# A change to a kernel

A Trainium2 kernel in Tile. Each change is traced through the code before it is run; then its result is given, and at the end why.

## The inputs

From the reference program:

~~~python
D_MODEL = 1024
BATCH = 1
SEQ = 2048
DEPTH = 1
D_PLE = 256
D_MIX = 2 * D_MODEL
ATT_HEADS = 16
ATT_KV_HEADS = 2
ATT_HEAD_DIM = 64
ATT_WIDTH = ATT_HEADS * ATT_HEAD_DIM
ATT_KV_WIDTH = ATT_KV_HEADS * ATT_HEAD_DIM
WINDOW = 128
BLOCK = 128
ROPE_DIM = ATT_HEAD_DIM // 4
ROPE_THETA = 500000.0
GLA_WIDTH = D_MIX - ATT_WIDTH
GLA_HEADS = 4
GLA_V_DIM = GLA_WIDTH // GLA_HEADS
GLA_K_DIM = GLA_V_DIM // 2
GLA_QK_WIDTH = GLA_HEADS * GLA_K_DIM
GLA_GATE_RANK = 16
GLA_GATE_NORMALIZER = 16.0
GLA_CHUNK = 64
EPS = 1e-6
SPLITS = (ATT_WIDTH, ATT_KV_WIDTH, ATT_KV_WIDTH,
          GLA_QK_WIDTH, GLA_QK_WIDTH, GLA_WIDTH,
          GLA_GATE_RANK,
          ATT_WIDTH, GLA_WIDTH)
D_IN_PROJ = sum(SPLITS)
kernel_name = 'hymba_swa_sink_gla_ple_block'
_first_inputs = setup_inputs
_drawn_inputs = setup_inputs
def setup_inputs(seed: int = 0) -> dict:
    key = jax.random.key(seed)
    ks = jax.random.split(key, 16)
    nrm = lambda k, shape, scale: jax.random.normal(k, shape, jnp.float32) * scale
    x = nrm(ks[0], (BATCH, SEQ, D_MODEL), 1.0)
    p = nrm(ks[1], (DEPTH, BATCH, SEQ, D_PLE), 1.0)
    positions = jnp.broadcast_to(jnp.arange(SEQ, dtype=jnp.int32), (BATCH, SEQ))
    return {
        'x': x,
        'p': p,
        'positions': positions,
        'norm_mix': 1.0 + nrm(ks[2], (DEPTH, D_MODEL), 0.02),
        'w_in': nrm(ks[3], (DEPTH, D_MODEL, D_IN_PROJ), D_MODEL ** -0.5),
        'attn_sinks': nrm(ks[4], (DEPTH, ATT_HEADS), 0.5),
        'w_gate_up': nrm(ks[5], (DEPTH, GLA_GATE_RANK, GLA_QK_WIDTH), GLA_GATE_RANK ** -0.5),
        'b_gate': nrm(ks[6], (DEPTH, GLA_QK_WIDTH), 0.1),
        'gla_norm': 1.0 + nrm(ks[7], (DEPTH, GLA_V_DIM), 0.02),
        'w_out': nrm(ks[8], (DEPTH, D_MIX, D_MODEL), D_MIX ** -0.5),
        'ple_norm': 1.0 + nrm(ks[9], (DEPTH, D_MODEL), 0.02),
        'w_ple_gate': nrm(ks[10], (DEPTH, D_MODEL, D_MODEL), D_MODEL ** -0.5),
        'w_ple_proj': nrm(ks[11], (DEPTH, D_PLE, D_MODEL), D_PLE ** -0.5),
        'final_norm': 1.0 + nrm(ks[12], (D_MODEL,), 0.02),
    }
def setup_inputs(seed=0):
    import zlib
    import numpy as np
    out = dict(_first_inputs(seed))
    spreads = {}
    factors = {'norm_mix': 3.774,
     'attn_sinks': 8.0,
     'b_gate': 3.459,
     'gla_norm': 7.882,
     'ple_norm': 8.0,
     'final_norm': 2.89}
    for name, (base, spread) in spreads.items():
        noise = np.random.default_rng([zlib.crc32(name.encode()), seed]).standard_normal(out[name].shape)
        drawn = base * np.exp(spread * noise) if base else spread * noise
        out[name] = __import__('jax').numpy.asarray(drawn.astype(out[name].dtype))
    for name, factor in factors.items():
        out[name] = (out[name] * factor).astype(out[name].dtype)
    return out
def setup_inputs(seed=0):
    import zlib
    import numpy as np
    out = dict(_drawn_inputs(seed))
    spreads = {}
    factors = {'attn_sinks': 25.338,
     'gla_norm': 8.595,
     'ple_norm': 200.0,
     'final_norm': 24.174,
     'p': 3.599,
     'w_ple_gate': 5.126,
     'w_ple_proj': 3.595}
    for name, (base, spread) in spreads.items():
        noise = np.random.default_rng([zlib.crc32(name.encode()), seed]).standard_normal(out[name].shape)
        drawn = base * np.exp(spread * noise) if base else spread * noise
        out[name] = __import__('jax').numpy.asarray(drawn.astype(out[name].dtype))
    for name, factor in factors.items():
        out[name] = (out[name] * factor).astype(out[name].dtype)
    return out
~~~

## The kernel

This version passes the check below. Parts that the changes do not touch are left out, as marked.

~~~python
import math
from contextlib import ExitStack
import numpy as np
import concourse.bass as bass
import concourse.tile as tile
from concourse import mybir
from concourse.masks import make_identity
from concourse._compat import with_exitstack
F32 = mybir.dt.float32
F32R = mybir.dt.float32r
BF16 = mybir.dt.bfloat16
I32 = mybir.dt.int32
# ... lines 13 to 16 left out
P = 128
S = 2048
D = 1024
KD = D // P
NT = S // P
HT = NT // 2
HTOK = HT * P
DPLE = 256
# ... lines 25 to 31 left out
SW = 272
@with_exitstack
def hybrid_block_kernel(
    ctx: ExitStack,
    tc: tile.TileContext,
    x, p_in, pos, norm_mix, w_in, sinks, w_gate_up, b_gate, gla_norm,
    w_out, ple_norm, w_ple_gate, w_ple_proj, final_norm, out,
):
    nc = tc.nc
    act, dve, pool, pe = nc.scalar, nc.vector, nc.gpsimd, nc.tensor
    PSUM = bass.MemoryType.PSUM
    dram = ctx.enter_context(tc.tile_pool(name="dram", bufs=1, space=bass.MemoryType.DRAM))
    yts = [dram.tile([P, 16, P], F32, name=f"yts{t}") for t in range(NT)]
    hs = [dram.tile([P, D], F32, name=f"hs{t}") for t in range(NT)]
    cp = ctx.enter_context(tc.tile_pool(name="cp", bufs=1))
    psum = ctx.enter_context(tc.tile_pool(name="psum", bufs=2, space=PSUM))
    def pt(tag, shape=(P, 512), dtype=F32, bufs=2):
        return psum.tile(list(shape), dtype, name=tag, tag=tag, bufs=bufs)
    identr = cp.tile([P, P], F32R, name="identr")
    ident = identr.bitcast(F32)
    with tc.tile_pool(name="idp", bufs=1) as idp:
# ... lines 53 to 55 left out
    def split(h, l, src, eng=None):
        act.activation(h, src, AF.Copy)
        (eng or dve).tensor_tensor(l, src, h, op=ALU.subtract)
    def rms_scale(ss, n):
        r = small.tile([P, 1], F32, name="rms", tag="rms", bufs=4)
        pool.tensor_scalar(r, ss, 1.0 / n, EPS, op0=ALU.mult, op1=ALU.add)
        pool.tensor_tensor(r, r, mhalf, op=ALU.pow)
        return r
    small = ctx.enter_context(tc.tile_pool(name="small", bufs=2))
# ... lines 65 to 67 left out
    act.activation(warm, mhalf, AF.Square)
    def gemm(ps, lhs_h, lhs_l, rhs_h, rhs_l, nk):
        for k in range(nk):
            pe.matmul(ps, lhs_h(k), rhs_h(k), start=(k == 0), stop=False)
            pe.matmul(ps, lhs_h(k), rhs_l(k), start=False, stop=False)
            pe.matmul(ps, lhs_l(k), rhs_h(k), start=False, stop=(k == nk - 1))
    p2p = {}
# ... lines 75 to 88 stand in the diff
        eng.tensor_tensor(o, i0, i1, op=ALU.add)
# ... lines 90 to 124 stand in the diff
        kvp = kvs.enter_context(tc.tile_pool(name="kvp", bufs=1, side="right"))
        rawp = p1.enter_context(tc.tile_pool(name="rawp", bufs=3))
        wps = [p1.enter_context(tc.tile_pool(name=f"wp{i}", bufs=1)) for i in range(2)]
        up = p1.enter_context(tc.tile_pool(name="up", bufs=1))
        c1 = p1.enter_context(tc.tile_pool(name="c1", bufs=1))
        wk = p1.enter_context(tc.tile_pool(name="wk", bufs=1))
        uth = up.tile([P, KD, HTOK], F32R, name="uth")
        utl = up.tile([P, KD, HTOK], F32R, name="utl")
# ... lines 133 to 137 left out
        dall = c1.tile([P, 4, NT, 2], F32, name="dall")
# ... lines 139 to 141 left out
        def w2(name, dtype=F32, shape=(P, 512)):
            return wk.tile(list(shape), dtype, name=name, tag="w2", bufs=6)
        def w4(name, dtype=F32, shape=(P, 1024)):
            return wk.tile(list(shape), dtype, name=name, tag="w4", bufs=4)
        def w1(name, dtype=F32, shape=(P, 256)):
            return wk.tile(list(shape), dtype, name=name, tag="w1", bufs=8)
# ... lines 148 to 156 left out
        csC = c1.tile([P, NT, 16], F32, name="csC")
        csS = c1.tile([P, NT, 16], F32, name="csS")
        def constants():
# ... lines 160 to 170 left out
            nc.sync.dma_start(sk, sinks.partition_broadcast(P))
            dve.tensor_scalar_mul(nsk, sk, -1.0)
            with nc.allow_non_contiguous_dma(reason="small"):
                nc.sync.dma_start(bg, b_gate.rearrange("(h p) -> p h", p=P))
            nc.sync.dma_start(gn, gla_norm.partition_broadcast(P))
# ... lines 176 to 181 left out
            for i in range(4):
                sl = slice(32 * i, 32 * i + 16)
                if i % 2 == 0:
                    act.activation(wup[sl, :], wu0[sl, :], AF.Copy)
                else:
                    act.activation(wu1[sl, :], wu0[sl, :], AF.Copy)
                    dve.tensor_tensor(wup[sl, :], wu0[sl, :], wu1[sl, :], op=ALU.subtract)
            pos_f = wk.tile([16, P], F32, name="pos_f", tag="w1", bufs=8)
            dve.tensor_copy(pos_f, pos_i)
            pp = pt("t")
            pe.transpose(pp[:, 0:16], pos_f, ident[0:16, 0:16])
            post = wk.tile([P, 16], F32, name="post", tag="w1", bufs=8)
            dve.tensor_copy(post, pp[:, 0:16])
            NF = 8
            ra_t = kvp.tile([P, 16, NT, NF], F32, name="ra_t", tag="pq", bufs=1)
            ki = w2("ki", I32, (P, NT, NF))
            if True:
# ... lines 199 to 202 left out
                dve.tensor_tensor(ang, fr, post.unsqueeze(2).broadcast_to([P, NT, NF]), op=ALU.mult)
                dve.tensor_scalar_mul(tmp, ang, 1.0 / (2 * math.pi))
# ... lines 205 to 210 left out
                dve.tensor_tensor(kl, kf, kh, op=ALU.subtract)
                c_1 = 6.28125
                c_2 = float(np.float32(round((2 * math.pi - c_1) * 2.0 ** 20) / 2.0 ** 20))
                c_3 = 2 * math.pi - c_1 - c_2
                dve.scalar_tensor_tensor(r, kh, -c_1, ang, op0=ALU.mult, op1=ALU.add)
                dve.scalar_tensor_tensor(r, kl, -c_1, r, op0=ALU.mult, op1=ALU.add)
                dve.scalar_tensor_tensor(r, kh, -c_2, r, op0=ALU.mult, op1=ALU.add)
                dve.scalar_tensor_tensor(r, kl, -c_2, r, op0=ALU.mult, op1=ALU.add)
                dve.scalar_tensor_tensor(r, kf, -c_3, r, op0=ALU.mult, op1=ALU.add)
                PI = float(np.nextafter(np.float32(math.pi), np.float32(0)))
# ... lines 221 to 224 left out
                dve.tensor_tensor(tmp, sh, sh, op=ALU.mult)
                for j in range(2):
                    dve.tensor_scalar(csC[:, :, 8 * j:8 * j + 8], tmp, -2.0, 1.0, op0=ALU.mult, op1=ALU.add)
                dve.tensor_scalar_mul(csS[:, :, 0:8], sn, -1.0)
                dve.tensor_copy(csS[:, :, 8:16], sn)
        def rope(q, nh, t):
            cb = csC[:, t, :].unsqueeze(1).broadcast_to([P, nh, 16])
            s0 = csS[:, t, 0:8].unsqueeze(1).broadcast_to([P, nh, 8])
            s1 = csS[:, t, 8:16].unsqueeze(1).broadcast_to([P, nh, 8])
            a = wk.tile([P, 4, 16], F32, name="ra", tag="ra", bufs=1)[:, 0:nh, :]
            b = wk.tile([P, 4, 16], F32, name="rb", tag="rb", bufs=1)[:, 0:nh, :]
            dve.tensor_tensor(a, q[:, :, 0:16], cb, op=ALU.mult)
            dve.tensor_tensor(b[:, :, 0:8], q[:, :, 8:16], s0, op=ALU.mult)
            dve.tensor_tensor(b[:, :, 8:16], q[:, :, 0:8], s1, op=ALU.mult)
# ... lines 239 to 259 stand in the diff
            gemm(ps[:, 0:n], lambda k: uth[:, k, ts_], lambda k: utl[:, k, ts_],
                 lambda k: w[0][:, k, c0:c0 + n], lambda k: w[1][:, k, c0:c0 + n], KD)
        def tr_gemm(ps, w, c0, q):
            ts_ = slice(q * 512, q * 512 + 512)
            gemm(ps, lambda k: w[0][:, k, c0:c0 + P], lambda k: w[1][:, k, c0:c0 + P],
                 lambda k: uth[:, k, ts_], lambda k: utl[:, k, ts_], KD)
        chains = []
        def tick():
            for c in list(chains):
                if next(c, True):
                    chains.remove(c)
        def spawn(c):
            chains.append(c)
        nm = c1.tile([P, D], F32, name="nm")
        xts = {}
        def u_load(half, lt):
            t = half * HT + lt
            if t not in xts:
                xts[t] = w4("xt")
                nc.sync.dma_start(xts[t], x[t * P:(t + 1) * P, :])
            return xts[t]
        def u_norm(half, lt):
            t = half * HT + lt
            xt = u_load(half, lt)
            junk = w2("junk", BF16, (P, 1024))
            ss = small.tile([P, 1], F32, name="ss", tag="ss", bufs=4)
            act.activation(junk, xt, AF.Square, accum_out=ss)
            rs = rms_scale(ss, D)
            xts[t] = (xt, rs)
        def u_scale(half, lt):
            xt, rs = xts[half * HT + lt]
            for sl in ((slice(0, 512), slice(512, 1024)) if half + lt == 0 else (slice(0, 1024),)):
                dve.scalar_tensor_tensor(xt[:, sl], xt[:, sl], rs, nm[:, sl], op0=ALU.mult, op1=ALU.mult)
        def u_tr(half, lt):
            xt, _ = xts.pop(half * HT + lt)
            for g in range(2):
                tp = pt("t")
                for j in range(4):
                    pe.transpose(tp[:, j * P:(j + 1) * P], xt[:, (4 * g + j) * P:(4 * g + j + 1) * P], ident)
                split(uth[:, 4 * g:4 * g + 4, lt * P:(lt + 1) * P],
                      utl[:, 4 * g:4 * g + 4, lt * P:(lt + 1) * P],
                      tp.rearrange("p (k n) -> p k n", k=4))
        vraw_prev = [None]
        def carry_kv():
            act.activation(kT[:, :, :, 0:P], kT[:, :, :, HT * P:(HT + 1) * P], AF.Copy)
            act.activation(vs[:, 0], vs[:, HT], AF.Copy)
        def section_a(half, lt, w):
            t = half * HT + lt
            ps = pt("acc")
            tok_gemm(ps, w, lt, 0, SW)
            ks = w1("ks", shape=(P, 2, 64))
            act.activation(ks, ps[:, 0:128].rearrange("p (h d) -> p h d", h=2), AF.Copy, scale=0.125)
# ... lines 312 to 315 left out
            yield
            rope(ks, 2, t)
            kst = w2("kst", F32R, (P, 2, 192))
            act.activation(kst[:, :, 0:64], ks, AF.Copy)
            pool.tensor_copy(kst[:, :, 128:192], kst[:, :, 0:64])
            dve.tensor_tensor(kst[:, :, 64:128], ks, kst[:, :, 0:64], op=ALU.subtract)
            split(vs[:, lt + 1, :, 0, :], vs[:, lt + 1, :, 1, :], vr, pool)
            if t > 0:
                dv = w1("dv", shape=(P, 2, 64))
                pool.tensor_tensor(dv, vr, vraw_prev[0], op=ALU.subtract)
# ... lines 326 to 336 left out
            tp = pt("t", dtype=F32R)
# ... lines 338 to 353 left out
        def att_tile(half, g, wq, lt, szas):
# ... lines 355 to 364 left out
            tp = pt("t", dtype=F32R)
# ... lines 366 to 397 left out
            tp = pt("t")
# ... lines 399 to 457 left out
        def v_block(wv, vt, lt):
            if lt % 4 == 0:
                vt[lt // 4] = w4("v", shape=(P, 4, 256))
            ps = pt("acc")
            tok_gemm(ps, wv, lt, 0, 256)
            act.activation(vt[lt // 4][:, lt % 4, :], ps[:, 0:256], AF.Copy)
# ... lines 464 to 467 left out
        def gla_prep(lt, qks, vt):
# ... lines 469 to 471 left out
            tp = pt("t")
            pe.transpose(tp[:, P:256], ki, ident)
            pe.matmul(tp[:, 0:P], ki, qd, start=True, stop=True)
            kt = w1("kt", F32R, (P, 2, P))
            split(kt[:, 0], kt[:, 1], tp[:, P:256])
            at = w1("at", F32R, (P, 2, P))
            atf = wk.tile([P, P], F32, name="atf", tag="atf", bufs=2)
            dve.tensor_tensor(atf, tp[:, 0:P], pmask, op=ALU.mult)
            split(at[:, 0], at[:, 1], atf, pool)
            qq = w1("qq", F32R, (P, 2, P))
            split(qq[:, 0], qq[:, 1], qd, pool)
            vv = w2("vv", F32R, (P, 2, 256))
            split(vv[:, 0], vv[:, 1], vt[lt // 4][:, l2, :])
            return kt, at, qq, vv
        def gla_tile(half, h, wz, lt, ops):
            t = half * HT + lt
            if t > 0:
                sd = w1("sd")
                dve.tensor_scalar(sd, st[:, h, :], dall[:, h, t - 1, 1:2], dall[:, h, t, 0:1],
                                  op0=ALU.mult, op1=ALU.mult)
                sh = w2("sh", F32R, (P, 2, 256))
                split(sh[:, 0], sh[:, 1], sd)
            yield
            kt, at, qq, vv = ops[lt]
            ps = pt("acc")
# ... lines 497 to 499 left out
            dve.scalar_tensor_tensor(m, m, 1.0, ps[:, 0:256], op0=ALU.add, op1=ALU.mult)
            pool.tensor_tensor(m, m, gn, op=ALU.mult)
            pk = pt("o")
# ... lines 503 to 507 left out
            po = pt("o")
# ... lines 509 to 512 left out
            ss = small.tile([P, 1], F32, name="ss", tag="ss", bufs=4)
            act.activation(y, po[:, 0:256], AF.Square, accum_out=ss)
            rs = rms_scale(ss, 256)
            dve.scalar_tensor_tensor(y, po[:, 0:256], rs, m, op0=ALU.mult, op1=ALU.mult)
            yield
            yield
            tq = pt("t")
            for j in range(2):
                pe.transpose(tq[:, j * P:(j + 1) * P], y[:, j * P:(j + 1) * P], ident)
            oy = w1("oyg", shape=(P, 2, P))
            act.activation(oy, tq[:, 0:256].rearrange("p (a n) -> p a n", a=2), AF.Copy)
            nc.sync.dma_start(yts[t][:, 8 + 2 * h:10 + 2 * h, :], oy)
        def run_chain(c):
# ... lines 526 to 531 stand in the diff
        nc.sync.dma_start(nm, norm_mix.partition_broadcast(P))
        pos_i = wk.tile([16, P], I32, name="pos_i", tag="w1", bufs=8)
        nc.sync.dma_start(pos_i, pos.rearrange("(t p) -> t p", p=P))
        u_load(0, 1)
# ... lines 536 to 542 left out
        u_scale(0, 2)
        u_tr(0, 1)
        def qk_weights(i):
            return load_w([(C_GQ + 128 * i, 128), (C_GK + 128 * i, 128)])
# ... lines 547 to 552 stand in the diff
                if half + s_ + 3 < HT:
                    u_norm(half, half + s_ + 3)
                    u_scale(half, half + s_ + 3)
                if half + s_ + 2 < HT:
                    u_tr(half, half + s_ + 2)
                if s_ < HT:
                    a = section_a(half, s_, wA)
                    next(a)
                    if half == 0 and s_ == 0:
                        constants()
                    tick()
                    spawn(a)
                if s_ == HT - 1:
                    wqk = qk_weights(0)
                if s_ == HT:
                    gla_gates(half, 0, 0, gates)
                if s_ >= LAG:
                    v_block(wv, vt, s_ - LAG)
                    tick()
            for i in range(4):
                if i > 0:
# ... lines 574 to 576 left out
                    for lt in range(HT):
                        if lt == 4:
                            gla_gates(half, i, 0, gates)
                        v_block(wv, vt, lt)
# ... lines 581 to 591 stand in the diff
                    for j in range(2):
                        qk_block(wqk, qks, gates, sub, j)
                        tick()
                qk_sub(0)
# ... lines 596 to 621 left out
                            za_block(wz, szas, j // 2, j % 2)
                            tick()
                        else:
                            run_chain(att_tile(half, g, wq, j, szas))
# ... lines 626 to 727 stand in the diff
                for j in range(2):
                    y = x2("y")
                    nc.sync.dma_start(y, yts[t + i][:, KD * ps_ + 4 * j:KD * ps_ + 4 * j + 4, :])
                    A.append(y)
            return A
        def load_x(ps_, t):
# ... lines 734 to 755 stand in the diff
                    act.activation(q[2 * i + n], q[2 * i + n], AF.Copy, scale=rs)
# ... lines 757 to 763 stand in the diff
                        dve.tensor_tensor(o, tp.rearrange("p (k n) -> p k n", k=4),
                                          pn[:, 4 * n:4 * n + 4].unsqueeze(2).broadcast_to([P, 4, P]), op=ALU.mult)
                        nc.sync.dma_start(hts[t + i][:, 4 * n:4 * n + 4, :], o)
            return transposes
        def load_h(t):
            A = []
            for i in range(2):
                for n in range(2):
                    y = x2("hT")
                    nc.sync.dma_start(y, hts[t + i][:, 4 * n:4 * n + 4, :])
# ... lines 774 to 912 stand in the diff
    import concourse.bacc as _bacc
    import concourse.tile as _tile
    from concourse import mybir as _mybir
    from concourse.bass_utils import run_bass_kernel_spmd as _run
    shapes = {"x": (S, D), "p": (S, DPLE), "positions": (S,), "norm_mix": (D,), "w_in": (D, DIN),
              "attn_sinks": (16,), "w_gate_up": (16, 512), "b_gate": (512,), "gla_norm": (256,),
              "w_out": (2 * D, D), "ple_norm": (D,), "w_ple_gate": (D, D), "w_ple_proj": (DPLE, D),
              "final_norm": (D,)}
    nc = _bacc.Bacc("TRN2", target_bir_lowering=False, num_devices=1)
    arrays, args = {}, []
    for name in _INS:
        a = np.ascontiguousarray(inputs[name]).reshape(shapes[name])
        arrays[f"in_{name}"] = a
        args.append(nc.dram_tensor(f"in_{name}", a.shape, _mybir.dt.from_np(a.dtype), kind="ExternalInput").ap())
    args.append(nc.dram_tensor("out_0", (S, D), _mybir.dt.float32, kind="ExternalOutput").ap())
# ... lines 928 to 930 left out
    return np.asarray(r.results[0]["out_0"]).reshape(1, S, D)
~~~

## The check

Each version is built for the chip and then run in the instruction-level simulator with its race detector on. The run must end, and the outputs must be finite and agree with the reference within bounds. A version can fail by a data race, a semaphore race, a deadlock, NaN or inf, wrong values, a read of memory that it has not written, or a refusal by the build. The simulator fills memory that was never written with NaN and refuses most reads of bytes that still belong to an earlier tile. Tile gives a tile its slot at its first write; tiles of one tag take their slots in the order in which the code first writes them, while other ready work may be reordered; a deadlock over slots is found when the kernel is built.

## Change 1, to the kernel above

~~~diff
--- before.py
+++ after.py
@@ -75,14 +75,11 @@
     NS = [slice(0, 512), slice(512, 1024)]
     hts = [dram.tile([P, KD, P], F32, name=f"hts{t}") for t in range(NT)]
     hp = [dram.tile([P, D], F32, name=f"hp{t}") for t in range(NT)]
-    def x4(name, shape=(P, D), dtype=F32, left=False):
-        if left:
-            return p2p["xpl"].tile(list(shape), dtype, name=name, tag="x4l", bufs=2)
-        return p2p["xpr"].tile(list(shape), dtype, name=name, tag="x4r", bufs=3)
+    tds = [dram.tile([P, 7, 2, 4, 512], F32, name=f"td{i}") for i in range(3)]
     def x2(name, shape=(P, 4, P), dtype=F32):
-        return p2p["xpb"].tile(list(shape), dtype, name=name, tag="x2", bufs=24)
-    def f2(name, shape=(P, 512), dtype=F32):
-        return p2p["fp"].tile(list(shape), dtype, name=name, tag="f2", bufs=8)
+        return p2p["xpb"].tile(list(shape), dtype, name=name, tag="x2", bufs=17)
+    def x2b(name, shape=(P, 512), dtype=F32):
+        return p2p["xpb"].tile(list(shape), dtype, name=name, tag="x2b", bufs=10)
     def diff(eng, o, i0, i1):
         eng.tensor_tensor(o, i0, i1, op=ALU.subtract)
     def add(eng, o, i0, i1):
@@ -90,35 +87,14 @@
     pn = small.tile([P, KD], F32, name="pn", tag="pn", bufs=1)
     with nc.allow_non_contiguous_dma(reason="small"):
         nc.sync.dma_start(pn, ple_norm.rearrange("(k p) -> p k", p=P))
-    def t_prep(src, k, out):
-        first = k == 0
-        raw = []
-        for kk in (k, k + 4):
-            r = x4("raw2", left=k % 2 == 1)
-            nc.sync.dma_start(r, src[kk * P:(kk + 1) * P, :])
-            raw.append(r)
-        r0, r1 = raw
-        pool_ = p2p["tpr" if first else "tpb"]
-        th, tl = [pool_.tile([P, 7, 512], F32R, name=f"t{c}", tag="T", bufs=2 if first else 6) for c in "hl"]
-        tm = x4("tm", (P, 2, 512))
-        out.append((th, tl))
-        yield
-        diff(dve, tm[:, 0], r0[:, NS[1]], r0[:, NS[0]])
-        split(th[:, 0], tl[:, 0], r0[:, NS[0]], dve)
-        yield
-        split(th[:, 1:3], tl[:, 1:3], r1.rearrange("p (a n) -> p a n", a=2), pool)
-        yield
-        split(th[:, 4], tl[:, 4], tm[:, 0], dve)
-        diff(dve, tm[:, 1], r1[:, NS[1]], tm[:, 0])
-        yield
-        split(th[:, 5], tl[:, 5], tm[:, 1], dve)
-        diff(dve, tm[:, 0], r1[:, NS[0]], tm[:, 1])
-        yield
-        diff(dve, tm[:, 1], r1[:, NS[1]], r0[:, NS[1]])
-        split(th[:, 6], tl[:, 6], tm[:, 1], pool)
-        yield
-        split(th[:, 3], tl[:, 3], tm[:, 0], pool)
-        yield
+    ORDER = (0, 4, 1, 6, 5, 2, 3)
+    srcs = [w_out[0:D, :], w_out[D:2 * D, :], w_ple_gate]
+    def load_T(ps_, which, T):
+        for i in which:
+            T[i] = p2p["tpr" if i in ORDER[:2] else "tpb"].tile(
+                [P, 2, 4, 512], F32R, name=f"T{i}", tag="T", bufs=2 if i in ORDER[:2] else 5)
+            for k in range(4):
+                nc.sync.dma_start(T[i][:, :, k, :].bitcast(F32), tds[ps_][:, i, :, k, :])
     p2r = ctx.enter_context(ExitStack())
     with ExitStack() as p1:
         kvs = p1.enter_context(ExitStack())
@@ -239,21 +215,34 @@
             dve.tensor_tensor(q[:, :, 0:16], a, b, op=ALU.add)
         w_v = w_in.rearrange("(k p) c -> p k c", p=P)
         slot = [0]
+        wds = {}
         def load_w(cols, fast=False):
             n = sum(c[1] for c in cols)
             wp = wps[slot[0] % 2]
             slot[0] += 1
             wh = wp.tile([P, KD, SW], F32R, name="wh", tag="wh")
             wl = wp.tile([P, KD, SW], F32R, name="wl", tag="wl")
+            key = tuple(cols)
+            saved = wds.get(key)
+            if saved is None:
+                wds[key] = dram.tile([P, 2, KD, n], F32, name=f"wd{len(wds)}")
             for k0 in range(0, KD, 2):
+                ks_ = slice(k0, k0 + 2)
+                if saved is not None:
+                    nc.sync.dma_start(wh[:, ks_, 0:n].bitcast(F32), saved[:, 0, ks_, :])
+                    nc.sync.dma_start(wl[:, ks_, 0:n].bitcast(F32), saved[:, 1, ks_, :])
+                    continue
                 raw = rawp.tile([P, 2, SW], F32, name="raw", tag="raw")
                 o = 0
                 for c0, m in cols:
-                    nc.sync.dma_start(raw[:, :, o:o + m], w_v[:, k0:k0 + 2, c0:c0 + m])
+                    nc.sync.dma_start(raw[:, :, o:o + m], w_v[:, ks_, c0:c0 + m])
                     o += m
-                act.activation(wh[:, k0:k0 + 2, 0:n], raw[:, :, 0:n], AF.Copy)
+                act.activation(wh[:, ks_, 0:n], raw[:, :, 0:n], AF.Copy)
                 eng = dve if fast and k0 % 4 == 0 else pool
-                eng.tensor_tensor(wl[:, k0:k0 + 2, 0:n], raw[:, :, 0:n], wh[:, k0:k0 + 2, 0:n], op=ALU.subtract)
+                eng.tensor_tensor(wl[:, ks_, 0:n], raw[:, :, 0:n], wh[:, ks_, 0:n], op=ALU.subtract)
+            if saved is None:
+                for i, part in enumerate((wh, wl)):
+                    nc.sync.dma_start(wds[key][:, i], part[:, :, 0:n].bitcast(F32))
             return wh, wl
         def tok_gemm(ps, w, lt, c0, n):
             ts_ = slice(lt * P, lt * P + P)
@@ -526,6 +515,35 @@
             next(c)
             tick()
             spawn(c)
+        def right_operands():
+            units = [(ps_, k, c) for ps_ in range(3) for k in range(4) for c in range(4)]
+            def piece(name, dtype=F32):
+                return rawp.tile([P, 2 * SW], dtype, name=name, tag="raw")[:, 0:512].rearrange("p (b n) -> p b n", b=4)
+            def load(ps_, k, c):
+                r = piece("rb")
+                for i, (kk, a) in enumerate(((0, 1), (0, 0), (1, 0), (1, 1))):
+                    nc.sync.dma_start(r[:, i], srcs[ps_][(k + 4 * kk) * P:(k + 4 * kk + 1) * P,
+                                                         512 * a + c * P:512 * a + c * P + P])
+                return r
+            r = load(*units[0])
+            yield
+            for n, (ps_, k, c) in enumerate(units):
+                tm = piece("tm")
+                diff(dve, tm[:, 1], r[:, 0], r[:, 1])
+                diff(dve, tm[:, 2], r[:, 3], tm[:, 1])
+                diff(dve, tm[:, 0], r[:, 2], tm[:, 2])
+                diff(dve, tm[:, 3], r[:, 3], r[:, 0])
+                for src, i0, m in ((r[:, 1:4], 0, 3), (tm, 3, 4)):
+                    h = piece("th", F32R)[:, 0:m]
+                    act.activation(h, src, AF.Copy)
+                    pool.tensor_tensor(src.bitcast(F32R), src, h, op=ALU.subtract)
+                    for j, part in enumerate((h.bitcast(F32), src)):
+                        nc.sync.dma_start(tds[ps_][:, i0:i0 + m, j, k, c * P:(c + 1) * P], part)
+                    if i0 == 0:
+                        yield
+                if n + 1 < len(units):
+                    r = load(*units[n + 1])
+                yield
         A_COLS = [(C_AK, 256), (C_GL, 16)]
         LAG = 1
         u_load(0, 0)
@@ -547,6 +565,7 @@
         for half in range(2):
             if half > 0:
                 carry_kv()
+                spawn(right_operands())
             wv = load_w([(C_GV, 256)])
             vt, gates = {}, {}
             for s_ in range(HT + LAG):
@@ -581,11 +600,9 @@
                         tick()
                 if half == 1 and i == 3:
                     kvs.close()
-                    for name in ("tpr", "xpr"):
-                        p2p[name] = p2r.enter_context(
-                            tc.tile_pool(name=name, bufs=1, side="right", reuse_waits="tile"))
-                    T0 = []
-                    spawn(t_prep(w_out[0:D, :], 0, T0))
+                    p2p["tpr"] = p2r.enter_context(tc.tile_pool(name="tpr", bufs=1, side="right", reuse_waits="tile"))
+                    T = [None] * 7
+                    load_T(0, ORDER[:2], T)
                 wz = load_w([(C_ZG + 256 * i, 256)])
                 qks = {}
                 def qk_sub(sub):
@@ -626,102 +643,52 @@
         while chains:
             tick()
     with ExitStack() as p2:
-        for name in ("xpl", "xpb", "tpb", "fp", "fs"):
+        for name in ("xpb", "tpb", "fs"):
             p2p[name] = p2.enter_context(tc.tile_pool(name=name, bufs=1, reuse_waits="tile"))
         fs = p2p["fs"]
-        def combos(A, gs=(0, 1)):
-            C = [[None] * 7 for _ in gs]
-            B = [[a[:, 2 * g:2 * g + 2, :] for a in A] for g in gs]
-            ss = [fs.tile([P, 2, P], F32, name="s", tag="fs", bufs=2) for g in gs]
-            def operand(i, j, src, eng):
-                C[j][i] = x2(f"c{i}", (P, 2, 2, P), F32R)
-                split(C[j][i][:, 0], C[j][i][:, 1], src, eng)
-            for step in range(7):
-                for j, s in enumerate(ss):
-                    a11, a12, a21, a22 = B[j]
-                    if step == 0:
-                        operand(0, j, a11, dve)
-                        add(dve, s, a21, a22)
-                        diff(pool, a21, a11, a21)
-                    elif step == 1:
-                        operand(1, j, a12, pool)
-                    elif step == 2:
-                        operand(4, j, s, dve)
-                        diff(dve, s, s, a11)
-                    elif step == 3:
-                        operand(5, j, s, dve)
-                    elif step == 4:
-                        diff(dve, s, a12, s)
-                        operand(2, j, s, dve)
-                    elif step == 5:
-                        operand(6, j, a21, pool)
+        load_T(0, ORDER[2:], T)
+        def combos(As):
+            Cs = [[None] * 7 for _ in As]
+            ss = [x2("s1") for _ in As]
+            for i in ORDER:
+                for C, (a11, a12, a21, a22), s_ in zip(Cs, As, ss):
+                    if i == 4:
+                        add(dve, s_, a21, a22)
+                    elif i == 6:
+                        diff(dve, a21, a11, a21)
+                    elif i == 5:
+                        diff(dve, s_, s_, a11)
+                    elif i == 2:
+                        diff(dve, s_, a12, s_)
+                    src = {0: a11, 4: s_, 1: a12, 6: a21, 5: s_, 2: s_, 3: a22}[i]
+                    C[i] = p2p["xpb"].tile([P, 2, 4, P], F32R, name=f"c{i}", tag="c", bufs=8)
+                    split(C[i][:, 0], C[i][:, 1], src)
+            return Cs
+        def prod(ps, C, T, i, sl=slice(0, 512), first=True):
+            t, c = T[i], C[i]
+            more = not first
+            for k in range(4):
+                pe.matmul(ps, c[:, 0, k, :], t[:, 0, k, sl], start=(first and k == 0), stop=False, skip_group_check=more)
+                pe.matmul(ps, c[:, 0, k, :], t[:, 1, k, sl], start=False, stop=False, skip_group_check=more)
+                pe.matmul(ps, c[:, 1, k, :], t[:, 0, k, sl], start=False, stop=(k == 3), skip_group_check=more)
+        def products(Cs, T, after, last=None):
+            banks = [{} for _ in Cs]
+            two = len(Cs) > 1
+            for i in ORDER:
+                if i == 6 and two:
+                    sw = psum.tile([P, 2, 512], F32, name="sw", tag="s", bufs=1)
+                for n, C in enumerate(Cs):
+                    if i == 3 and last:
+                        last(n, C)
+                        continue
+                    below = {1: 0, 2: 4, 3: 6}.get(i)
+                    if below is None:
+                        ps = sw[:, n] if i == 6 and two else pt("acc" if i in (0, 6) or two and i == 5 else "o")
                     else:
-                        operand(3, j, a22, pool)
-            return C
-        def prod(ps, C, T, i, k, sl=slice(0, 512)):
-            th, tl = T[k]
-            c = C[k // 2][i]
-            j = k % 2
-            pe.matmul(ps, c[:, 0, j, :], th[:, i, sl], start=(k == 0), stop=False)
-            pe.matmul(ps, c[:, 0, j, :], tl[:, i, sl], start=False, stop=False)
-            pe.matmul(ps, c[:, 1, j, :], th[:, i, sl], start=False, stop=(k == 3))
-        def products(C, T, q, wide, fresh, hook=None, halves=False):
-            q11, q12, q21, q22 = q
-            order = (0, 1, 5, 4, 2, 6, 3) if fresh else (0, 5, 6, 4, 1, 2, 3)
-            if wide:
-                sw = psum.tile([P, 2, 512], F32, name="sw", tag="s", bufs=1)
-                bank = [pt("acc"), pt("acc"), pt("o"), pt("o"), sw[:, 0], sw[:, 1], pt("t")]
-                bank = dict(zip(order, bank))
-                for k in range(4):
-                    for i in order if k == 3 else (0, 1, 4, 5, 2, 6, 3):
-                        prod(bank[i], C, T, i, k)
-                def get(i):
-                    return bank[i]
-            else:
-                def get(i):
-                    ps = pt(("acc", "o")[order.index(i) % 2])
-                    for k in range(4):
-                        prod(ps, C, T, i, k)
-                    return ps
-            if fresh:
-                act.activation(q11, get(0), AF.Copy)
-                ps = get(1)
-                add(dve, q21, q11, get(5))
-                add(dve, q11, q11, ps)
-                add(dve, q22, q21, get(4))
-                hook(0)
-                add(dve, q12, q22, get(2))
-                hook(1)
-                ps = get(6)
-                add(dve, q22, q22, ps)
-                add(dve, q21, q21, ps)
-                hook(2)
-                if halves:
-                    for sl, tag in ((slice(0, 256), "acc"), (slice(256, 512), "o")):
-                        ps = pt(tag)
-                        for k in range(4):
-                            prod(ps[:, 0:256], C, T, 3, k, sl)
-                        add(dve, q21[:, sl], q21[:, sl], ps[:, 0:256])
-                else:
-                    add(dve, q21, q21, get(3))
-                hook(3)
-                return
-            p1, u, v = f2("p1"), f2("u"), f2("v")
-            act.activation(p1, get(0), AF.Copy)
-            add(pool, q11, q11, p1)
-            add(dve, u, p1, get(5))
-            add(pool, q12, q12, u)
-            add(dve, v, u, get(6))
-            add(pool, q22, q22, v)
-            add(pool, q21, q21, v)
-            if hook:
-                hook()
-            ps = get(4)
-            add(dve, q12, q12, ps)
-            add(dve, q22, q22, ps)
-            add(dve, q11, q11, get(1))
-            add(dve, q12, q12, get(2))
-            add(dve, q21, q21, get(3))
+                        ps = banks[n][below]
+                    prod(ps, C, T, i, first=below is None)
+                    banks[n][i] = ps
+                    after(i, n, ps)
         def load_y(ps_, t):
             A = []
             for i in range(2):
@@ -734,22 +701,46 @@
             q = []
             for i in range(2):
                 for ns in NS:
-                    xt = x2("xt2", (P, 512))
+                    xt = x2b("xt2")
                     nc.sync.dma_start(xt, hp[t + i][:, ns] if ps_ else x[(t + i) * P:(t + i + 1) * P, ns])
                     q.append(xt)
             return q
-        def out_pair(ps_, t, C, q, T, wide, hook):
-            products(C, T, q, wide, False, hook)
-            for i in range(2):
-                for n in range(2):
-                    nc.sync.dma_start((hs if ps_ else hp)[t + i][:, NS[n]], q[2 * i + n])
+        def out_block(ps_, prs, Cs, qs, T, posts):
+            us = [x2("u", (P, 512)) for _ in prs]
+            dst = (hp, hs)[ps_]
+            def store(n, i, j):
+                nc.sync.dma_start(dst[2 * prs[n] + i][:, NS[j]], qs[n][2 * i + j])
+            def after(i, n, ps):
+                q11, q12, q21, q22 = qs[n]
+                u = us[n]
+                if i == 0:
+                    act.activation(u, ps, AF.Copy)
+                elif i in (4, 6):
+                    add(dve, q22, q22, ps)
+                elif i == 1:
+                    add(dve, q11, q11, ps)
+                    store(n, 0, 0)
+                elif i == 5:
+                    add(dve, u, u, ps)
+                    add(dve, q12, q12, u)
+                    add(dve, q22, q22, u)
+                    store(n, 1, 1)
+                    add(dve, q21, q21, u)
+                elif i == 2:
+                    add(dve, q12, q12, ps)
+                    store(n, 0, 1)
+                elif i == 3:
+                    add(dve, q21, q21, ps)
+                    store(n, 1, 0)
+                if i in (1, 6) and n == 0 and posts:
+                    posts.pop(0)()
+            products(Cs, T, after)
         def norm_pair(t, q):
-            hT = [f2("hTo", (P, 4, P)) for _ in q]
             for i in range(2):
                 ss = small.tile([P, 2], F32, name="ssh", tag="ssh", bufs=4)
                 for n in range(2):
-                    act.activation(hT[2 * i + n].rearrange("p k n -> p (k n)"), q[2 * i + n], AF.Square,
-                                   accum_out=ss[:, n:n + 1])
+                    junk = fs.tile([P, 512], BF16, name="junk", tag="junk", bufs=1)
+                    act.activation(junk, q[2 * i + n], AF.Square, accum_out=ss[:, n:n + 1])
                 pool.tensor_tensor(ss[:, 0:1], ss[:, 0:1], ss[:, 1:2], op=ALU.add)
                 rs = rms_scale(ss[:, 0:1], D)
                 for n in range(2):
@@ -757,7 +748,7 @@
             def transposes():
                 for i in range(2):
                     for n in range(2):
-                        o = hT[2 * i + n]
+                        o = x2("hTo", (P, 4, P))
                         tp = pt("t")
                         for j in range(4):
                             pe.transpose(tp[:, j * P:(j + 1) * P], q[2 * i + n][:, j * P:(j + 1) * P], ident)
@@ -774,139 +765,162 @@
                     A.append(y)
             return A
         def load_r(t):
-            pTs = load_p(t)
             hr = []
-            for i in range(2):
-                for ns in NS:
-                    h = x2("hr", (P, 512))
-                    nc.sync.dma_start(h, hs[t + i][:, ns])
-                    hr.append(h)
-            return hr, pTs
+            for ns in NS:
+                h = x2("hr", (P, 512))
+                nc.sync.dma_start(h, hs[t][:, ns])
+                hr.append(h)
+            return hr
         def load_p(t):
-            pi = x2("pi", (P, 2, DPLE))
-            nc.sync.dma_start(pi, p_in[t * P:(t + 2) * P, :].rearrange("(i p) c -> p i c", p=P))
-            pTs = []
-            for i in range(2):
-                pT = fs.tile([P, 2, 2, P], F32R, name="pT", tag="pT", bufs=3)
-                tp = pt("t")
-                for j in range(2):
-                    pe.transpose(tp[:, j * P:(j + 1) * P], pi[:, i, j * P:(j + 1) * P], ident)
-                split(pT[:, 0], pT[:, 1], tp[:, 0:256].rearrange("p (k n) -> p k n", k=2))
-                pTs.append(pT)
-            return pTs
+            pi = x2("pi", (P, DPLE))
+            nc.sync.dma_start(pi, p_in[t * P:(t + 1) * P, :])
+            pT = fs.tile([P, 2, 2, P], F32R, name="pT", tag="pT", bufs=2)
+            tp = pt("t")
+            for j in range(2):
+                pe.transpose(tp[:, j * P:(j + 1) * P], pi[:, j * P:(j + 1) * P], ident)
+            split(pT[:, 0], pT[:, 1], tp[:, 0:256].rearrange("p (k n) -> p k n", k=2))
+            return pT
         def proj(pT, pp=None):
             if pp is None:
                 pp = psum.tile([P, 2, 512], F32, name="pp", tag="s", bufs=1)
                 pp = [pp[:, 0], pp[:, 1]]
-            for ps, ns in zip(pp, NS):
+            for n, ps in enumerate(pp):
                 for k in range(2):
-                    pe.matmul(ps, pT[:, 0, k, :], wq_[k][0][:, ns], start=(k == 0), stop=False)
-                    pe.matmul(ps, pT[:, 0, k, :], wq_[k][1][:, ns], start=False, stop=False)
-                    pe.matmul(ps, pT[:, 1, k, :], wq_[k][0][:, ns], start=False, stop=(k == 1))
+                    pe.matmul(ps, pT[:, 0, k, :], wq_[k][n][0], start=(k == 0), stop=False)
+                    pe.matmul(ps, pT[:, 0, k, :], wq_[k][n][1], start=False, stop=False)
+                    pe.matmul(ps, pT[:, 1, k, :], wq_[k][n][0], start=False, stop=(k == 1))
             return pp
-        def gate_pair(t, C, hr, pTs, T, wide, fn, post):
-            q = [f2(f"q{i}") for i in range(4)]
-            last = t + 2 == NT
-            pps = {}
-            sums = [small.tile([P, 3], F32, name="s2", tag="s2", bufs=4) for _ in range(2)]
-            def gated(i, n, sl=slice(0, 512), c=None):
-                o = q[2 * i + n][:, sl]
-                c = n if c is None else c
+        def gate_block(prs, Cs, T, posts):
+            two = len(prs) > 1
+            last = prs[-1] == NP - 1
+            qs = [[x2(f"q{i}", (P, 512)) for i in range(4)] for _ in prs]
+            hrs, pTs = {}, {}
+            def gated(n, i, j, pps, sums, sl=slice(0, 512), c=None):
+                o = qs[n][2 * i + j][:, sl]
+                c = j if c is None else c
                 act.activation(o, o, AF.Sigmoid)
-                dve.tensor_tensor(o, o, pps[i][n][:, sl], op=ALU.mult)
-                add(dve if last else pool, o, o, hr[2 * i + n][:, sl])
+                dve.tensor_tensor(o, o, pps[j][:, sl], op=ALU.mult)
+                add(dve if last else pool, o, o, hrs[n, i][j][:, sl])
                 junk = fs.tile([P, 512], BF16, name="junk", tag="junk", bufs=1)
-                act.activation(junk[:, sl], o, AF.Square, accum_out=sums[i][:, c:c + 1])
-            def finish(i):
-                s2 = sums[i]
+                act.activation(junk[:, sl], o, AF.Square, accum_out=sums[:, c:c + 1])
+            def finish(n, i, s2):
                 add(dve, s2[:, 0:1], s2[:, 0:1], s2[:, 1:2])
                 if i and last:
                     add(dve, s2[:, 0:1], s2[:, 0:1], s2[:, 2:3])
                 rs2 = rms_scale(s2[:, 0:1], D)
-                for n, ns in enumerate(NS):
-                    o = q[2 * i + n]
+                t = 2 * prs[n] + i
+                for j, ns in enumerate(NS):
+                    o = qs[n][2 * i + j]
                     if last and not i:
                         act.activation(o, o, AF.Copy, scale=rs2)
-                        pool.tensor_tensor(o, o, fn[:, ns], op=ALU.mult)
+                        pool.tensor_tensor(o, o, fn[j], op=ALU.mult)
                     else:
-                        dve.scalar_tensor_tensor(o, o, rs2, fn[:, ns], op0=ALU.mult, op1=ALU.mult)
-                    nc.sync.dma_start(out[(t + i) * P:(t + i + 1) * P, ns], o)
-            def hook(step):
-                if step == 0:
-                    if post:
-                        post()
-                    pps[0] = proj(pTs[0])
+                        dve.scalar_tensor_tensor(o, o, rs2, fn[j], op0=ALU.mult, op1=ALU.mult)
+                    nc.sync.dma_start(out[t * P:(t + 1) * P, ns], o)
+            def sums():
+                return small.tile([P, 3], F32, name="s2", tag="s2", bufs=4)
+            def banks():
+                return [pt("t"), pt("t")] if two else None
+            def after(i, n, ps):
+                q11, q12, q21, q22 = qs[n]
+                if i == 0:
+                    act.activation(q21, ps, AF.Copy)
+                elif i == 4:
+                    act.activation(q22, ps, AF.Copy)
+                elif i == 1:
+                    act.activation(q11, ps, AF.Copy)
+                elif i == 6:
+                    add(dve, q22, q22, ps)
+                elif i == 5:
+                    add(dve, q21, q21, ps)
+                    add(dve, q22, q22, q21)
+                elif i == 2:
+                    add(dve, q12, q21, ps)
+                    s2 = sums()
+                    pps = proj(pTs[n, 0], banks())
+                    gated(n, 0, 0, pps, s2)
+                    gated(n, 0, 1, pps, s2)
                     if last:
-                        pps[1] = proj(pTs[1], [pt("t"), pt("t")])
-                elif step == 1:
-                    gated(0, 0)
-                    gated(0, 1)
-                    if not last:
-                        finish(0)
-                elif step == 2:
-                    if last:
-                        gated(1, 1)
-                elif last:
-                    gated(1, 0, slice(0, 256))
-                    gated(1, 0, slice(256, 512), 2)
-                    finish(0)
-                    finish(1)
-                else:
-                    pps[1] = proj(pTs[1])
-                    gated(1, 1)
-                    gated(1, 0)
-                    finish(1)
-            products(C, T, q, wide, True, hook, last)
+                        state["s"] = s2
+                        state["p"] = proj(pTs[n, 1], [pt("t"), pt("t")])
+                        state["s1"] = sums()
+                        gated(n, 1, 1, state["p"], state["s1"])
+                    else:
+                        finish(n, 0, s2)
+                elif i == 3:
+                    add(dve, q21, q21, ps)
+                    s2 = sums()
+                    pps = proj(pTs[n, 1], banks())
+                    gated(n, 1, 1, pps, s2)
+                    gated(n, 1, 0, pps, s2)
+                    finish(n, 1, s2)
+                if i in (1, 6) and n == 0 and posts:
+                    posts.pop(0)()
+                    if not posts and two:
+                        load_wq()
+                if i == (5 if two else 6):
+                    for h in range(1 if two else 2):
+                        pTs[n, h] = load_p(2 * prs[n] + h)
+                        hrs[n, h] = load_r(2 * prs[n] + h)
+                if i == 2 and two:
+                    pTs[n, 1] = load_p(2 * prs[n] + 1)
+                    hrs[n, 1] = load_r(2 * prs[n] + 1)
+            state = {}
+            def halves(n, C):
+                q21 = qs[n][2]
+                b6 = state["b6"]
+                add(dve, q21, q21, b6)
+                for sl, tag in ((slice(0, 256), "acc"), (slice(256, 512), "o")):
+                    ps = pt(tag)
+                    prod(ps[:, 0:256], C, T, 3, sl)
+                    add(dve, q21[:, sl], q21[:, sl], ps[:, 0:256])
+                gated(n, 1, 0, state["p"], state["s1"], slice(0, 256))
+                gated(n, 1, 0, state["p"], state["s1"], slice(256, 512), 2)
+                finish(n, 0, state["s"])
+                finish(n, 1, state["s1"])
+            def after_last(i, n, ps):
+                if i == 6:
+                    state["b6"] = ps
+                after(i, n, ps)
+            products(Cs, T, after_last if last else after, halves if last else None)
         NP = NT // 2
-        srcs = [w_out[0:D, :], w_out[D:2 * D, :], w_ple_gate]
-        def drain(g):
-            for _ in g:
-                pass
-        def turn(src, A, T):
-            if not T:
-                drain(t_prep(src, 0, T))
-            C = combos(A, (0,))
-            drain(t_prep(src, 1, T))
-            drain(t_prep(src, 2, T))
-            C += combos(A, (1,))
-            drain(t_prep(src, 3, T))
-            return T, C
-        T, C = turn(srcs[0], load_y(0, 0), T0)
-        q = load_x(0, 0)
-        post = None
-        for ps_ in range(2):
-            for pr in range(NP):
-                if pr < NP - 1:
-                    A = load_y(ps_, 2 * pr + 2)
-                    Cn = combos(A) if pr < NP - 2 else combos(A, (0,)) + combos(A, (1,))
-                    qn = load_x(ps_, 2 * pr + 2)
-                elif ps_ == 0:
-                    Tn, Cn = turn(srcs[1], load_y(1, 0), [])
-                    qn = load_x(1, 0)
-                else:
-                    Tn, Cn = turn(srcs[2], load_h(0), [])
-                out_pair(ps_, 2 * pr, C, q, T, pr in (0, NP - 1), post)
-                post = norm_pair(2 * pr, q) if ps_ else None
-                C, q = Cn, qn
-            T = Tn
-        rest = load_r(0)
-        fn = x4("fn", left=True)
-        nc.sync.dma_start(fn, final_norm.partition_broadcast(P))
-        wq_ = []
-        for k in range(2):
-            hl = [x4(f"wp{c}", dtype=F32R, left=(k == 0 and c == "h")) for c in "hl"]
-            for ns in NS:
-                raw = x2("raw3", (P, 512))
-                nc.sync.dma_start(raw, w_ple_proj[k * P:(k + 1) * P, ns])
-                split(hl[0][:, ns], hl[1][:, ns], raw, dve)
-            wq_.append(hl)
-        for pr in range(NP):
-            if pr < NP - 1:
-                Cn = combos(load_h(2 * pr + 2))
-                rn = load_r(2 * pr + 2)
-            gate_pair(2 * pr, C, *rest, T, pr == 0, fn, post)
-            post = None
-            C, rest = Cn, rn
+        wq_, fn = [], []
+        def load_wq():
+            for n, ns in enumerate(NS):
+                fn.append(x2b(f"fn{n}"))
+                nc.sync.dma_start(fn[n], final_norm[ns].partition_broadcast(P))
+            for k in range(2):
+                wq_.append([])
+                for ns in NS:
+                    hl = [x2b(f"wp{c}", dtype=F32R) for c in "hl"]
+                    raw = x2("raw3", (P, 512))
+                    nc.sync.dma_start(raw, w_ple_proj[k * P:(k + 1) * P, ns])
+                    split(hl[0], hl[1], raw, dve)
+                    wq_[k].append(hl)
+        pairs = [(0, 1), (2,), (3,), (4,), (5,), (6, 7)]
+        blocks = [(ps_, prs) for ps_ in range(2) for prs in pairs]
+        blocks += [(2, (0, 1))] + [(2, (pr,)) for pr in range(2, NP)]
+        def left(ps_, prs):
+            return combos([load_h(2 * pr) if ps_ == 2 else load_y(ps_, 2 * pr) for pr in prs])
+        def residual(ps_, prs):
+            return [load_x(ps_, 2 * pr) for pr in prs] if ps_ < 2 else None
+        Cs, qs = left(*blocks[0]), residual(*blocks[0])
+        posts = []
+        for n, (ps_, prs) in enumerate(blocks):
+            Tn = T
+            if n + 1 < len(blocks):
+                nxt = blocks[n + 1]
+                if nxt[0] > ps_:
+                    Tn = [None] * 7
+                    load_T(nxt[0], ORDER, Tn)
+                Csn, qsn = left(*nxt), residual(*nxt)
+            if ps_ < 2:
+                out_block(ps_, prs, Cs, qs, T, posts)
+            else:
+                gate_block(prs, Cs, T, posts)
+            if ps_ == 1:
+                posts = [norm_pair(2 * pr, q) for pr, q in zip(prs, qs)]
+            Cs, qs, T = Csn, qsn, Tn
 _INS = ["x", "p", "positions", "norm_mix", "w_in", "attn_sinks", "w_gate_up", "b_gate", "gla_norm",
         "w_out", "ple_norm", "w_ple_gate", "w_ple_proj", "final_norm"]
 def kernel(**inputs):
~~~

### Trace

1. Hunks in order.
   - Helpers: `x4`/`f2` go. `x2` drops to 17 slots, and `x2b` (10) and DRAM `tds` arrive. `load_T` replaces `t_prep`.
   - `load_w` gains the DRAM cache `wds`.
   - `right_operands` is a new chain on tag `raw` (3 slots).
   - It is spawned at half 1, and `load_T(0, ORDER[:2], T)` stands at i == 3.
   - `combos`/`prod`/`products` are rewritten: tag `c` (8 slots), accumulation onto earlier banks.
   - `out_block`, `norm_pair`, `load_r`, `load_p`, `gate_block`, `load_wq` and the block loop are new or changed.

2. Operand indices. `load` places b12, b11, b21, b22 at r 0..3. `r[:, 1:4]` goes to `tds` 0,1,2 = b11, b21, b22, as the old `th[:, 0]` and `th[:, 1:3]`. tm1 = b12-b11 is 4, tm2 = b22-tm1 is 5, tm0 = b21-tm2 is 3, tm3 = b22-b12 is 6. With `i0=3, m=4`, tm0..tm3 land at 3,4,5,6. All four diffs precede the in-place `src.bitcast(F32R)` write, so none reads a residue. The seven indices equal the old ones.

3. Are the `raw` slots enough? Per unit the order is r, tm, h1, h2, next r. At h2, r and h1 are being stored and need nothing later, so one frees. A suspended chain holds at most r, tm and h1 with their stores already issued, or one fresh r. In half 1 a `load_w` with a saved key takes no `raw` tile; an unseen key would take tiles used at once. No cycle.

4. Is `tds[0]` written before `load_T(0, ORDER[:2], T)`? Sixteen units of two yields plus one give 33 ticks. The half-1 section loop ticks 8 times at `section_a` and 8 times after `v_block`: 16. Each i then ticks twice in every `qk_sub`, and once in each `run_chain(att_tile(...))`, plus za blocks. Over i = 0..2 that is well above 17. The remaining five tiles load after `while chains: tick()`, when all 48 units are issued. DRAM tiles are tracked, so the reads wait for the stores.

5. `wds`. The key is the column tuple, the tile is [P,2,KD,n], and both parts are stored after their last k0 write. Reloading fills `wh[:, ks_, 0:n]` for four k0 values, covering KD = 8. Only columns 0:n are used. Values were rounded before storing, so the F32 bitcast moves the same bits.

6. Space in phase 2. Old: T 28+84, x4 12+8, f2 16, x2 48, fs 2+6+1, making 205 KiB. New: T 32+80, x2 34, x2b 20, c 8*4 = 32, fs 4+1, making 203 KiB. The new set is below the old one, which fitted.

7. Algebra. `combos`: s = a21+a22 (4), a21 = a11-a21 (6), s-a11 (5), a12-s (2). The 4 add precedes the a21 overwrite. Output: u = P0, bank 0 then holds P0+P1 for q11; q22 gets P4, P6 and u = P0+P5; q12 gets u and bank 4 = P4+P2; q21 gets u and bank 6 = P6+P3. These are the old sums. The gate branch gives the same, with `halves` adding `b6` = P6 before P3.

8. Accumulating onto a bank after a read: `start=False` leaves the bits set by the earlier group, so the matmuls add, as the Trainium skill's PSUM page states. `start` clears a whole bank, but every product that starts has its own bank: `sw[:, 0]` and `sw[:, 1]` are 2 KiB each. Banks total acc 2, o 2, t 2, s 2 = 8. In two-pair mode `i == 5` takes `acc` after bank 0's read at i == 1. In single mode i=0,6 take `acc` and i=4,5 take `o`; `halves` waits for banks 0 and 5, both read by then.

9. Slot cycle for `x2` at block (0,(6,7)). Current operands take 10, next (1,(0,1)) 10, then `us` 2: 22 against 17. Five must free without u. With 8 c slots, i = 0,4,1,6 are split for both pairs, freeing a21 twice, and the i=5 diff frees a11 twice. Product 0 needs only c, T and `acc`; it frees c0, so c5 is written and the i=2 diff frees a12 twice. That is six, and product 4 frees more. No cycle.

10. `x2b` at block (1,(6,7)). Pair 5's q holds 4 until its post at i == 1, and the new q's need 8: 12 against 10. Pair 7's q21 and q22 wait. The i=4 add of pair 7 stalls, but product 1 of pair 6 uses bank 0, and the post needs only `t` banks and `hTo`. For `hTo` in x2: next block 10, us 2, a22 of the current two pairs, making 14, so 3 remain. The post runs and frees 4. Block (1,(2,)) after (1,(0,1)) is alike: 8+4, with q21 and q22 waiting for the first post.

11. Gate block (2,(0,1)). `load_wq` takes fn 2 and wp 8, exactly 10 `x2b`. It is issued when the second post empties `posts`, releasing the last four q's. It is called once, since later `posts` is empty, and `proj` first reads `wq_` at i == 2, later. x2 peak at i == 2, n = 0: q 6, q12 1, next 5, hr 4, making 16, with a `pi` slot to spare. After `finish(n, 0, ...)` q11, q12 and two hr free. Pair 1 then peaks near 16. `pT` with 2 slots: each row's tile is read by `proj` before the reload that needs its slot.

12. Last block: `state["s"]`, `["p"]`, `["s1"]` are set at i == 2 and `b6` at i == 6, both before `halves`. `pTs[n, 1]` was loaded at i == 6. The three sums columns are all written before `finish(n, 1, ...)`. Except for the last block's second row, single-mode `proj` uses tag `s`, whose `sw` exists only for two pairs.

13. No fault was found. The tightest new access is the x2/x2b pair around the two-pair blocks; it closes because products 0 and 4 need no `u` to free c slots and posts do not depend on the stalled adds. Residual doubts are the builder's handling of F32R tiles filled through a `bitcast(F32)` DMA, and slot order at a margin of one or two. The forecast is that the version passes.

Verdict before the run: it passes the check (chance of passing: 77 in 100).

### Result

The version passed the check. It also gave the right result on a Trainium2 chip.

## Why change 1 passed

A near version deadlocked:

~~~text
DeadlockException: Deadlock detected!
Tile t_20733 (needed by I-20735, InstMatmult from kernel.py::793) is waiting for a slot of tag 't' (without tag= or offset=, a tile's tag is its name) of pool 'psum' (bufs=2); all of that tag's slots are held by t_20700, t_20706.
Tile pT_20699 (needed by I-20703, InstActivation from kernel.py::57) is waiting for a slot of tag 'pT' (without tag= or offset=, a tile's tag is its name) of pool 'fs' (bufs=2); all of that tag's slots are held by pT_20662, pT_20668.
[cut]
~~~

From that version to this one (the hunks that bear on the fault; 2 others are left out):

~~~diff
--- before.py
+++ after.py
@@ -767,22 +767,18 @@
         def load_r(t):
             hr = []
-            for i in range(2):
-                for ns in NS:
-                    h = x2("hr", (P, 512))
-                    nc.sync.dma_start(h, hs[t + i][:, ns])
-                    hr.append(h)
+            for ns in NS:
+                h = x2("hr", (P, 512))
+                nc.sync.dma_start(h, hs[t][:, ns])
+                hr.append(h)
             return hr
         def load_p(t):
-            pi = x2("pi", (P, 2, DPLE))
-            nc.sync.dma_start(pi, p_in[t * P:(t + 2) * P, :].rearrange("(i p) c -> p i c", p=P))
-            pTs = []
-            for i in range(2):
-                pT = fs.tile([P, 2, 2, P], F32R, name="pT", tag="pT", bufs=2)
-                tp = pt("t")
-                for j in range(2):
-                    pe.transpose(tp[:, j * P:(j + 1) * P], pi[:, i, j * P:(j + 1) * P], ident)
-                split(pT[:, 0], pT[:, 1], tp[:, 0:256].rearrange("p (k n) -> p k n", k=2))
-                pTs.append(pT)
-            return pTs
+            pi = x2("pi", (P, DPLE))
+            nc.sync.dma_start(pi, p_in[t * P:(t + 1) * P, :])
+            pT = fs.tile([P, 2, 2, P], F32R, name="pT", tag="pT", bufs=2)
+            tp = pt("t")
+            for j in range(2):
+                pe.transpose(tp[:, j * P:(j + 1) * P], pi[:, j * P:(j + 1) * P], ident)
+            split(pT[:, 0], pT[:, 1], tp[:, 0:256].rearrange("p (k n) -> p k n", k=2))
+            return pT
         def proj(pT, pp=None):
             if pp is None:
@@ -842,10 +838,10 @@
                     add(dve, q12, q21, ps)
                     s2 = sums()
-                    pps = proj(pTs[n][0], banks())
+                    pps = proj(pTs[n, 0], banks())
                     gated(n, 0, 0, pps, s2)
                     gated(n, 0, 1, pps, s2)
                     if last:
                         state["s"] = s2
-                        state["p"] = proj(pTs[n][1], [pt("t"), pt("t")])
+                        state["p"] = proj(pTs[n, 1], [pt("t"), pt("t")])
                         state["s1"] = sums()
                         gated(n, 1, 1, state["p"], state["s1"])
@@ -864,6 +860,10 @@
                         load_wq()
                 if i == (5 if two else 6):
-                    pTs[n] = load_p(2 * prs[n])
-                    hrs[n] = load_r(2 * prs[n])
+                    for h in range(1 if two else 2):
+                        pTs[n, h] = load_p(2 * prs[n] + h)
+                        hrs[n, h] = load_r(2 * prs[n] + h)
+                if i == 2 and two:
+                    pTs[n, 1] = load_p(2 * prs[n] + 1)
+                    hrs[n, 1] = load_r(2 * prs[n] + 1)
             state = {}
             def halves(n, C):
~~~

The easiest place to break is the two-pair gate block `(2, (0, 1))`, where tag `pT` has 2 slots and `banks()` also draws on the 2 `t` banks.

In the near version `load_p` made both rows' `pT` at once, and `if i == (5 if two else 6)` ran it for n = 0 and n = 1 before any `i == 2` step. That asks for four `pT` tiles. Pair 0's two (likely `pT_20662`, `pT_20668`) are freed only by `proj`. Pair 1's transposes fill both `t` banks (likely `t_20700`, `t_20706`), and their `split` waits for `pT_20699`. `proj` for pair 0 then needs `t_20733` from `banks()`. Each waits for the other. The message gives the two full tags, and the code closes the cycle: the `pT` slots are held by tiles whose last reader, `proj`, is written after the waiting `split`, and the `t` slots by tiles whose reader is a `split` that itself waits for a `pT` slot.

Here `for h in range(1 if two else 2)` loads one row per pair at i == 5, so two `pT` are live and both `t` banks drain. At i == 2, `proj(pTs[n, 0], banks())` and the `gated` calls come first. Only then does `if i == 2 and two` load row 1, into the slot that `proj` released. In single mode both rows fit the 2 slots, and `proj` uses tag `s` except for the last block's second row.

The trace in hindsight. The forecast was right. Step 11 decided it: "each row's tile is read by `proj` before the reload that needs its slot" is the property that the near version lacked. It was given one sentence and no walk over n = 0 and n = 1, and the shared use of `t` by `load_p` and `banks()` was not joined to it. Step 13 ranked x2/x2b as the tightest place instead. No step that the verdict rests on proves to be false, but step 3 errs in counting `tm` among the tiles whose stores are already issued: at the first yield of a unit only `r` and h1 are stored, and `tm` is stored after it. Step 4 rested partly on left-out lines for its later tick count. The pass, in the simulator and on the chip, settles the doubts of step 13 over F32R tiles filled through a `bitcast(F32)` DMA and over slot order.

To carry over. When a block is widened to interleave two items, count for each small tag the tiles that every item writes before the first item's reader runs. Then check whether that reader itself needs a slot of a tag that the waiting writers hold.
